# A change to a kernel

A Trainium2 kernel in raw Bass. Each change is traced through the code before it is run; then its result is given, and at the end why.

## The inputs

From the reference program:

~~~python
D_MODEL = 1024
BATCH = 1
SEQ = 512
DEPTH = 2
DEC_BATCH = 8
DEC_SEQ = 4
PAST_LEN = 1024
PAGE_SIZE = 128
N_MIXERS = 2
N_NSA = (DEPTH + 1) // 2
N_ML = DEPTH // 2
NSA_HEADS = 16
NSA_KV_HEADS = 4
NSA_HPG = NSA_HEADS // NSA_KV_HEADS
HEAD_DIM = D_MODEL // NSA_HEADS
CMP_LEN = 32
CMP_STRIDE = 16
CMP_HID = HEAD_DIM
SEL_BLK = 64
SEL_TOPK = 16
WINDOW = 512
Q_BLK = 128
FORCE_BONUS = 1e4
NSA_Q_W = NSA_HEADS * HEAD_DIM
NSA_KV_W = NSA_KV_HEADS * HEAD_DIM
NSA_IN = NSA_Q_W + 6 * NSA_KV_W + 3 * NSA_HEADS
ML_HEADS = 8
ML_DQK = D_MODEL // (2 * ML_HEADS)
ML_DV = D_MODEL // ML_HEADS
ML_CHUNK = 64
ML_QK_W = ML_HEADS * ML_DQK
ML_V_W = ML_HEADS * ML_DV
ML_IN = 2 * ML_QK_W + 2 * ML_V_W + 2 * ML_HEADS
D_FF = 4 * D_MODEL
CONV_W = 3
RMS_EPS = 1e-6
MASK_NEG = -1e30
kernel_name = "nsa_mlstm_hybrid_decode_step"
~~~

The reference program's inputs, by name, type and shape:

~~~text
x_prompt: float32 [1, 512, 1024]
x_sample: float32 [8, 4, 1024]
cache_nsa_kv: float32 [1, 80, 128, 4, 4, 64]
cache_nsa_win: float32 [1, 8, 512, 2, 4, 64]
state_mlstm_C: float32 [1, 8, 8, 128, 64]
state_mlstm_n: float32 [1, 8, 8, 64]
state_mlstm_m: float32 [1, 8, 8]
state_ffn_conv: float32 [2, 8, 2, 8192]
page_table: int32 [8, 8]
norm_g: float32 [2, 4, 1024]
w_nsa_in: float32 [1, 1024, 2608]
w_nsa_out: float32 [1, 1024, 1024]
w_cmp1: float32 [1, 2, 32, 64, 64]
w_cmp2: float32 [1, 2, 64, 64]
cmp_pos: float32 [1, 32, 2, 64]
w_ml_in: float32 [1, 1024, 3088]
b_ml_gate: float32 [1, 2, 8]
ml_head_norm: float32 [1, 1024]
w_ml_out: float32 [1, 1024, 1024]
w_ffn_up: float32 [2, 1024, 8192]
ffn_conv_w: float32 [2, 3, 8192]
ffn_conv_b: float32 [2, 8192]
w_ffn_down: float32 [2, 4096, 1024]
~~~

## The kernel

This version passes the check below. Parts that the changes do not touch are left out, as marked.

~~~python
from contextlib import ExitStack
import concourse.bass as bass
import numpy as np
from concourse import mybir
F32 = mybir.dt.float32
I32 = mybir.dt.int32
ALU = mybir.AluOpType
ACT = mybir.ActivationFunctionType
AX = mybir.AxisListType.X
P = 128
D = 1024
KT = D // P
# ... lines 13 to 15 left out
T = SEQ + SMP
# ... lines 17 to 26 left out
NCMP, NCMP_P = 63, 31
# ... lines 28 to 33 left out
SLOT = KT * 256
def tables():
    t, at = {}, {}
    t["ident"] = np.eye(P)
# ... lines 38 to 40 left out
    tq = (np.arange(4)[None, :, None] * P + p[:, None, None]) - (16 * np.arange(NCMP_P) + 31)[None, None, :]
    t["negc"] = np.where(tq >= 0, -tq, NEG).reshape(P, 4 * NCMP_P)
# ... lines 43 to 122 left out
        return M_MOG + 2 * (k - W_ML - 8 + 1)
    return M_MO + 2 * (k - W_MO + 1)
def loaded(k):
    return 16 * (k // RING + Q_LOADS + (AO_LOADS - 1 if k >= W_AO else 0))
def trunk(nc, A, O, at, n_const):
    ctx = ExitStack()
    with ctx:
        def sb(name, width, dt=F32, rows=P):
            return ctx.enter_context(nc.sbuf_tensor(name, [rows, width], dt))
        def sem(name):
            return ctx.enter_context(nc.semaphore(name))
        PS = ctx.enter_context(nc.psum_tensor("PS", [P, 8, 512], F32))
        XT = sb("XT", KT * T)[:, :].rearrange("p (k t) -> p k t", k=KT)
        HTF = sb("HT", KT * T)
        HT = HTF[:, :].rearrange("p (k t) -> p k t", k=KT)
        OT = HT
        CONST = sb("CONST", n_const)
        ring = sb("ring", RING * SLOT)
        R = ring[:, :].rearrange("p (s k c) -> p s k c", s=RING, k=KT)
        NG = sb("NG", 64)
        CW = sb("CW", 384)
        CB = sb("CB", 128)
        HN = sb("HN", 8)
        POS = sb("POS", 32)
        WG = sb("WG", KT * 64)[:, :].rearrange("p (k c) -> p k c", k=KT)
        ones = sb("ones", P)
        eps = sb("eps", 1)
        turn = sb("turn", 4)
        RT = sb("RT", T)
        RR = sb("RR", T)
        PT_I = sb("PT_I", PAGES * NB, I32, 1)
        ARENA = 30900
        arena = sb("arena", ARENA)
        def const(name, dims=None, **kw):
            c, rows, n = at[name]
            ap = CONST[0:rows, c:c + n]
            return ap.rearrange(dims, **kw) if dims else ap
        ident = CONST[:, at["ident"][0]:at["ident"][0] + P]
        def area(start):
            place = [start]
            def take(size, dims=None, rows=P, **kw):
                c = place[0]
                place[0] += size
                assert place[0] <= ARENA, place[0]
                ap = arena[0:rows, c:c + size]
                return ap.rearrange(dims, **kw) if dims else ap
            take.place = place
            return take
        ZT = arena[:, ARENA - KT * T:ARENA].rearrange("p (k t) -> p k t", k=KT)
        SQ = arena[:, 0:KT * T].rearrange("p (k t) -> p k t", k=KT)
        a = area(0)
        KVP = a(4 * KVW, "p (i c) -> p i c", i=4)
        KVS = a(KVW)
        QT = a(KT * T, "p (n t) -> p n t", n=KT)
        KTS = a(4 * T, "p (r g t) -> p r g t", r=2, g=2)
        g_at = a.place[0]
        G = a(5 * 48, "p (i c) -> p i c", i=5)
        GS = a(NB * 3, "p (b c) -> p b c", b=NB)
        W1 = a(2 * 8 * P, "p (c a m) -> p c a m", c=2, a=8)
        W2 = a(2 * HD, "p (c d) -> p c d", c=2)
        BP = a(8)
        CJ = a(16 * 256, "p (l c) -> p l c", l=8)
        ct_at = a.place[0]
        CT = a(3 * 512, "p (s g c j) -> p s g c j", s=3, g=4, c=2)
        T1 = a(512, "p (c g j) -> p c g j", c=2, g=4)
        T2 = a(512, "p (c g j) -> p c g j", c=2, g=4)
        GL = a(512, "p (c g j) -> p c g j", c=2, g=4)
        KCT = a(128, "p (g j) -> p g j", g=2)
        VC = a(256)
        scratch_at = a.place[0]
        B2 = a(2048, "p (s g c) -> p s g c", s=2, g=2)
        BC = a(496, "p (s g i j) -> p s g i j", s=2, g=2, i=4)
        SB = a(4 * 512, "p (s c) -> p s c", s=4)
        PTS = a(4 * 512, "p (s c) -> p s c", s=4)
# ... lines 197 to 202 stand in the diff
        RNG, RHN, RPOS = x_(128), x_(128), x_(256)
        RCW, RCB = x_(384, "p (i c) -> p i c", i=3), x_(128)
        f = area(0)
        YT = f(32 * T, "p (k t) -> p k t", k=32)
        U = f(4 * 562, "p (s c) -> p s c", s=4)
        CV = f(4 * 560, "p (s c) -> p s c", s=4)
        UB = f(64 * 16, "p (c r) -> p c r", c=64)
        UL = f(64 * 18, "p (c r) -> p c r", c=64)
        free0 = f.place[0]
        assert free0 + 2476 <= ARENA - KT * T
        quad = lambda ap: ap.rearrange("p (k t) -> p k t", t=HALF)
        WS = [arena[:, free0:free0 + 1536].rearrange("p (s k c) -> p s k c", s=3, k=4),
              CONST[:, P:P + 1536].rearrange("p (s k c) -> p s k c", s=3, k=4)]
        XS = arena[:, ARENA - KT * T:ARENA - KT * T + 12 * HALF].rearrange("p (s k t) -> p s k t", s=3, k=4)
        z0_ = ARENA - KT * T + 12 * HALF
        P1T = [RT[:, 0:HALF], RT[:, HALF:T]]
        Q7T = [RR[:, 0:HALF], RR[:, HALF:T]]
        Q5T = [arena[:, z0_:z0_ + HALF], arena[:, z0_ + HALF:z0_ + 2 * HALF]]
        u0_ = 32 * T
        YS2 = [quad(arena[:, u0_ + i * 4 * HALF:u0_ + (i + 1) * 4 * HALF]) for i in range(4)]
        YS3 = [quad(HTF[:, i * 4 * HALF:(i + 1) * 4 * HALF]) for i in range(4)]
        YS4 = [[(0, quad(arena[:, u0_ + 16 * HALF:u0_ + 20 * HALF]))],
               [(0, quad(ring[:, SLOT:SLOT + 4 * HALF]))],
               [(0, quad(ring[:, SLOT + 4 * HALF:SLOT + 7 * HALF])),
                (3, quad(arena[:, free0 + 1536:free0 + 1536 + HALF]))],
               [(0, quad(arena[:, free0 + 1536 + HALF:free0 + 1536 + 3 * HALF])),
                (2, quad(CONST[:, P + 1536:P + 1536 + 2 * HALF]))]]
        def y_sum4(kg, k):
            for k0, ap in YS4[kg][::-1]:
                if k >= k0:
                    return ap[:, k - k0, :]
        SI = arena[0:16, KT * T:KT * T + 8192]
        SO = arena[0:18, KT * T:KT * T + 8192]
        YR = arena[:, 13000:13000 + 5 * D].rearrange("p (i c) -> p i c", i=5)
        NP2 = NB // 2
        SELV = [ring[:, b * 2048:(b + 1) * 2048].rearrange("p (g c) -> p g c", g=PAGES) for b in range(2)]
        SELK = [ring[:, (2 + b) * 2048:(3 + b) * 2048].rearrange("p (g c) -> p g c", g=PAGES) for b in range(2)]
        s_ = area(0)
        WBK = [s_(1024, "p (i c) -> p i c", i=4) for _ in range(2)]
        WBV = [s_(1024, "p (i c) -> p i c", i=4) for _ in range(2)]
        SPT = s_(15 * P, "p (j r) -> p j r", j=15)
        assert s_.place[0] <= 4 * KVW
        CJR = ring[:, 0:4096].rearrange("p (l c) -> p l c", l=8)
        def rows_at(n, b):
            return CJ if b == 0 else (CJR if n == 0 else QT[:, :, 0:SEQ])
        KTW = [KTS[:, b, :, 0:SEQ] for b in range(2)]
        s_ = area(scratch_at)
        KTB = [s_(2048, "p (g t) -> p g t", g=2) for _ in range(2)]
        SP_ = s_(1664)
        QB = s_(4 * ROWS, "p (b g r) -> p b g r", b=2, g=2)
        KC2 = [KCT, s_(128, "p (g j) -> p g j", g=2)]
        VC2 = [VC, s_(256)]
        SST, SE = s_(12), s_(60)
        PCN, AT = arena[:, g_at:g_at + 64], arena[:, g_at + 64:g_at + 64 + P]
        OP = CONST[:, P:P + 256]
        m_ = area(0)
        QM = m_(4 * T, "p (n t) -> p n t", n=4)
        KM = m_(4 * T, "p (n t) -> p n t", n=4)
        VA = m_(5 * MLH * (DV + 1), "p (i h v) -> p i h v", i=5, h=MLH)
        OS = m_(KT * T, "p (k t) -> p k t", k=KT)
        NUM = m_(2 * MLH * (DV + 1), "p (s h v) -> p s h v", s=2, h=MLH)
        KW = m_(5 * 512, "p (i h d) -> p i h d", i=5, h=MLH)
        SQH = arena[:, m_.place[0]:m_.place[0] + MLH * DV].rearrange("p (h v) -> p h v", h=MLH)
        IG, LF, BB, MS_, R1, C1, WI, EM = (m_(T, rows=MLH) for _ in range(8))
        RD = m_(512, "p (s c) -> p s c", rows=MLH, s=2)
        EX = m_(512, "p (s h t) -> p s h t", s=2, h=2)
        SM = m_(512, "p (s h t) -> p s h t", s=2, h=2)
        TK = m_(120, "p (i q h) -> p i q h", i=5, q=3)
        DCB = m_(96, "p (h g) -> p h g", h=MLH)
        CS = m_(8 * (DV + 1), "p (n g v) -> p n g v", n=4, g=2)
        MST = m_(8 * 8, "p (q h) -> p q h", q=8)
        MP, DC, GB, DCT = m_(12, rows=MLH), m_(12, rows=MLH), m_(2, rows=MLH), m_(8, rows=MLH)
        DD = m_(96, "p (h g) -> p h g", rows=MLH, h=MLH)
        CT0 = m_(MLH * 4 * (DV + 1), "p (h q v) -> p h q v", h=MLH, q=4)
# ... lines 277 to 321 left out
        s_stg, s_qk, s_tt, s_nm, s_ex, s_sc, s_tp, s_te, s_pv, s_ot, s_nc = (
            sem(n) for n in ("s_stg", "s_qk", "s_tt", "s_nm", "s_ex", "s_sc", "s_tp", "s_te", "s_pv", "s_ot", "s_nc"))
# ... lines 324 to 359 left out
        def unit_width(br, i):
            return NCMP_P if br == 0 else (i + 1) * P
# ... lines 362 to 424 left out
                    sp.wait_ge(s_jp, TURN["a", n, 0, 7] + 1)
                    chunks(n + 1, 0, after[0])
                if n >= 1:
                    sp.wait_ge(s_spv, 2 * n)
                else:
                    sp.wait_ge(s_jp, TURN["a", 0, 1, 7] + 1)
                for b in range(2):
                    selected(SELV[b], 768, pages[b], s_slv[b])
                if after:
                    sp.wait_ge(s_jp, TURN["a", n, 1, 7] + 1)
                    chunks(n + 1, 1, after[1])
                pages = after
        def nsa_pe(pe):
            mm, tr = nc.tensor.matmul, nc.tensor.transpose
            def compress(first, e8, e1, ready):
                ready()
                for a_ in range(8):
                    if not (first and a_ < 2):
                        pe.wait_ge(s_cte, e8 + a_ - 1)
                    elif a_ == 0:
                        pe.wait_ge(s_tke, 5)
                    turn_rows(a_)
                    if a_ >= 1:
                        first_layer(e8, a_ - 1)
                first_layer(e8, 7)
            def turn_rows(a_):
                for gp in range(2):
                    for c in range(2):
                        q = 2 * gp + c
                        last = tr(PS[:, a_ % 2, q * P:(q + 1) * P],
                                  CJ[:, a_, c * 256 + gp * P:c * 256 + (gp + 1) * P], ident)
                last.then_inc(s_ctp, 1)
            def first_layer(e8, a_):
                pe.wait_ge(s_cte, e8 + a_ + 1)
                for c in range(2):
                    last = mm(PS[:, 2 + c, 0:256], W1[:, c, a_, :], CT[:, a_ % 3, :, c, :],
                              start=(a_ == 0), stop=(a_ == 7))
                last.then_inc(s_cm, 1)
            def second_layer(e1):
                pe.wait_ge(s_gl, e1 + 1)
                for g2 in range(2):
                    mm(PS[64 * g2:64 * g2 + 64, 3, 0:2 * NCMP], W2[0:HD, 0, :], GL[0:HD, 0, g2:4:2, 0:NCMP],
                       start=True, stop=True)
                for g in range(4):
                    last = mm(PS[0:NCMP, 3, 128 + g * HD:128 + (g + 1) * HD], GL[0:HD, 1, g, 0:NCMP], W2[0:HD, 1, :],
                              start=True, stop=True)
                last.then_inc(s_kc, 1)
            def prompt_ready():
                pe.wait_ge(s_cjp, 16)
            pe.wait_ge(s_w1, 192)
            pe.wait_ge(s_tke, 5)
            for c in range(2):
                for a_ in range(8):
                    last = mm(PS[:, 4, 2 * c:2 * c + 2], W1[:, c, a_, :], POS[:, 16 * c + a_:16 * c + 16:8],
                              start=(a_ == 0), stop=(a_ == 7))
            last.then_inc(s_bp, 1)
            compress(True, 0, 0, prompt_ready)
            second_layer(0)
            pe.wait_ge(s_kce, 1)
            def scores(p):
                n, i, br = PAIRS[p]
                w = unit_width(br, i)
                if p >= 2:
                    pe.wait_ge(s_tt, 2 * (p - 1))
                for g2 in range(2):
                    rows = slice(64 * g2, 64 * g2 + 64)
                    key = KCT[rows, n // 4, 0:w] if br == 0 else KTS[rows, br - 1, n // 4, 0:w]
                    mm(PS[:, 2 * (p % 2) + g2, 0:w], QT[rows, n, i * P:(i + 1) * P], key, start=True, stop=True)\
                        .then_inc(s_qk, 1)
            def turn_probs(p):
                n, i, br = PAIRS[p]
                for g2 in range(2):
                    u = 2 * p + g2
                    pe.wait_ge(s_sc, u + 1)
# ... lines 499 to 508 stand in the diff
                gp = n // 4
                if p % 12 == 0 and n >= 2:
                    pe.wait_ge(s_ot, n - 1)
                pe.wait_ge(s_te, 2 * p + 2)
                for k in range(1 if br == 0 else i + 1):
                    for g2 in range(2):
                        u = 2 * p + g2
                        out = PS[64 * g2:64 * g2 + 64, 6 + n % 2, i * P:(i + 1) * P]
                        if br == 0:
                            last = mm(out, VC[0:NCMP_P, gp * P + 64 * g2:gp * P + 64 * g2 + 64],
                                      PTS[0:NCMP_P, u % 4, 0:P], start=True, stop=False)
                        else:
                            c0 = 256 + 512 * br + gp * P + 64 * g2
                            last = mm(out, KVP[:, k, c0:c0 + 64], PTS[:, u % 4, k * P:(k + 1) * P],
                                      start=False, stop=(br == 2 and k == i))
                last.then_inc(s_pv, 1)
            for p in range(NP + 3):
                if p < NP:
                    scores(p)
                if 2 <= p < NP + 2:
                    turn_probs(p - 2)
                if p >= 3:
                    values(p - 3)
            pe.wait_ge(s_ot, 8)
            def turn_ready(k):
                if k >= 2:
                    pe.wait_ge(s_jd, TURN_D[k - 2])
                    pe.wait_ge(s_ja, TURN_A[k - 2])
            def copied(k):
                pe.wait_ge(s_jd, TURN_D[k])
                pe.wait_ge(s_ja, TURN_A[k])
            def turn_chunk(n, b, a_):
                k = TURN["a", n, b, a_]
                if a_ == 0:
                    pe.wait_ge(s_cjl[b], 128 * (n + 1))
                turn_ready(k)
                for gp in range(2):
                    for c in range(2):
                        q = 2 * gp + c
                        last = tr(PS[:, k % 2, q * P:(q + 1) * P],
                                  rows_at(n, b)[:, a_, c * 256 + gp * P:c * 256 + (gp + 1) * P], ident)
                last.then_inc(s_jp, 1)
            def hidden(n, b, a_):
                copied(TURN["a", n, b, a_])
                if a_ == 0 and 2 * n + b > 0:
                    pe.wait_ge(s_jo, 2 * n + b)
                    if b == 0:
                        pe.wait_ge(s_kbd, n)
                        pe.wait_ge(s_kba, n)
                for c in range(2):
                    last = mm(PS[:, 2 + c, 0:256], W1[:, c, a_, :], CT[:, (16 * n + 8 * b + a_) % 3, :, c, :],
                              start=(a_ == 0), stop=(a_ == 7))
                last.then_inc(s_f1, 1)
            def turn_keys(n, b, q):
                k = TURN["k", n, b, q]
                if q < 4:
                    pe.wait_ge(s_slk[b], 128 * (n + 1))
                else:
                    pe.wait_ge(s_wbk[b], 16 * (n + 1))
                turn_ready(k)
                for j in range(4):
                    src = (SELK[b][:, 4 * (q % 2) + j, (q // 2) * P:(q // 2 + 1) * P] if q < 4
                           else WBK[b][:, j, (q - 4) * P:(q - 3) * P])
                    last = tr(PS[:, k % 2, j * P:(j + 1) * P], src, ident)
                last.then_inc(s_jp, 1)
            def sample_blocks(n):
                pe.wait_ge(s_gp, n + 1)
                for b in range(2):
                    rows = slice(64 * b, 64 * b + 64)
                    for g2 in range(2):
                        mm(PS[64 * g2:64 * g2 + 64, 2 + b, 0:2 * NCMP], W2[rows, 0, :], GL[rows, 0, g2:4:2, 0:NCMP],
                           start=True, stop=True)
                    for g in range(4):
# ... lines 582 to 620 left out
            def turn_window(p):
# ... lines 622 to 624 left out
                for j in range(4):
                    last = tr(PS[:, k % 2, j * P:(j + 1) * P], SP_[:, 1056 + j * P:1056 + (j + 1) * P], ident)
# ... lines 627 to 629 left out
                tr(PS[0:SMP, k % 2, 0:P], SP_[:, 1568:1600], ident)
                tr(PS[0:NCMP, k % 2, P:2 * P], SP_[:, 1600:1663], ident).then_inc(s_jp, 1)
            def turn_selected(p):
                pe.wait_ge(s_ssc, 3 * p + 3)
                for hf in range(2):
                    k = TURN["t", p, hf]
                    turn_ready(k)
                    for j in range(4):
                        last = tr(PS[:, k % 2, j * P:(j + 1) * P], SP_[:, (4 * hf + j) * P:(4 * hf + j + 1) * P], ident)
# ... lines 639 to 641 left out
                tr(PS[0:SMP, k % 2, 0:P], SP_[:, 1024:1056], ident).then_inc(s_jp, 1)
# ... lines 643 to 668 left out
            def turn_heads(p):
# ... lines 670 to 672 left out
                for gp in range(2):
                    last = tr(PS[:, k % 2, gp * P:(gp + 1) * P], OP[:, gp * P:(gp + 1) * P], ident)
# ... lines 675 to 727 left out
        def nsa_act(act):
# ... lines 729 to 747 left out
            for p in range(NP + 2):
                if p >= 2:
                    n, i, br = PAIRS[p - 2]
                    w = unit_width(br, i)
                    for g2 in range(2):
# ... lines 753 to 755 left out
                        act.wait_ge(s_tp, e + 1)
                        if br == 0:
                            copy(PTS[0:NCMP_P, e % 4, 0:P], PS[0:NCMP_P, 4 + g2, 0:P]).then_inc(s_te, 1)
                        else:
                            copy(PTS[:, e % 4, 0:w], PS[:, 4 + g2, 0:w]).then_inc(s_te, 1)
                if p < NP:
                    n, i, br = PAIRS[p]
                    w = unit_width(br, i)
                    for g2 in range(2):
                        u = 2 * p + g2
                        if p >= 3:
                            act.wait_ge(s_tp, u - 5)
                        act.wait_ge(s_tt, u + 1)
                        nc.scalar.activation(PB[:, u % 6, 0:w], SB[:, u % 4, 0:w], ACT.Exp, scale=-1.0,
# ... lines 770 to 833 left out
                    probs_copy(TURN["w", p], 8)
                    chunk_copy(n, 0, 6)
                    chunk_copy(n, 0, 7)
                else:
                    probs_copy(TURN["w", p], 8)
                    exps(p, 2, 1)
                probs_copy(TURN["t", p, 0], 0)
                act.wait_ge(s_spv, 2 * p + 2)
                copy(OP, PS[:, 6, 0:256]).then_inc(s_oc, 1)
                if more:
                    second_batch(n, p)
                else:
                    heads_copy(p)
        def nsa_dve(dve, chain):
            v = nc.vector
            def compress(first, e8, e1):
                for a_ in range(0, 8, 2):
                    dve.wait_ge(s_ctp, e8 + a_ + 1)
                    if not (first and a_ < 3):
                        dve.wait_ge(s_cm, e8 + a_ - 2)
                    if not (first and a_ == 0):
                        dve.wait_ge(s_cte, e8 + a_)
                    for g2, dst, src in turned(a_, a_ % 2):
                        last = v.tensor_copy(dst, src)
                    last.then_inc(s_cte, 1)
                joined(e8, e1)
            def joined(e8, e1):
                dve.wait_ge(s_cm, e8 + 8)
                for c in range(2):
                    last = v.tensor_copy(T1[0:HD, c, :, 0:NCMP],
                                         PS[HD:P, 2 + c, 0:256].rearrange("p (g j) -> p g j", g=4)[:, :, 1:64])
                last.then_inc(s_t1, 1)
                dve.wait_ge(s_t1, e1 + 1)
                for c in range(2):
                    last = v.tensor_tensor(T2[0:HD, c, :, 0:NCMP],
                                           PS[0:HD, 2 + c, 0:256].rearrange("p (g j) -> p g j", g=4)[:, :, 0:NCMP],
                                           T1[0:HD, c, :, 0:NCMP], ALU.add)
                last.then_inc(s_t2, 1)
            def blocks(e1):
                dve.wait_ge(s_kc, e1 + 1)
                v.tensor_copy(KCT[:, :, 0:NCMP], PS[:, 3, 0:2 * NCMP].rearrange("p (g j) -> p g j", g=2))
                v.tensor_copy(VC[0:NCMP, :], PS[0:NCMP, 3, 128:384]).then_inc(s_kce, 1)
            dve.wait_ge(s_bp, 1)
            v.tensor_copy(BP[0:HD, 4:6], PS[HD:P, 4, 1:4:2])
            chain.link(v.tensor_copy(BP[HD:P, 4:6], PS[0:HD, 4, 0:4:2]))
            v.tensor_tensor(BP[0:HD, 0:2], PS[0:HD, 4, 0:4:2], BP[0:HD, 4:6], ALU.add)
            v.tensor_tensor(BP[HD:P, 0:2], PS[HD:P, 4, 1:4:2], BP[HD:P, 4:6], ALU.add).then_inc(s_bpe, 1)
            compress(True, 0, 0)
            blocks(0)
            dve.wait_ge(s_ge, 5)
            dve.wait_ge(s_kce, 1)
            slopes = const("slopes")
            fc = Chain(dve, s_nc)
            def bias_tables(n):
                for g2 in range(2):
                    sl = slopes[:, 2 * n + g2:2 * n + g2 + 1]
                    v.tensor_scalar(B2[:, n % 2, g2, :], const("negd"), sl, None, ALU.mult)
                    last = v.tensor_scalar(BC[:, n % 2, g2].rearrange("p i j -> p (i j)"), const("negc"), sl, None,
                                           ALU.mult)
                last.then_inc(s_stg, 1)
            def biased(p):
                n, i, br = PAIRS[p]
                w = unit_width(br, i)
                if p % 12 == 0:
                    dve.wait_ge(s_stg, n + 1)
                for g2 in range(2):
                    u = 2 * p + g2
                    if p >= 2:
                        dve.wait_ge(s_ex, u - 3)
                    dve.wait_ge(s_qk, u + 1)
                    v.memset(turn[0:1, 2 * (p % 2) + g2:2 * (p % 2) + g2 + 1], 0.0)
                    bias = BC[:, n % 2, g2, i, :] if br == 0 else B2[:, n % 2, g2, (3 - i) * P:512]
                    v.tensor_tensor_reduce(out=SB[:, u % 4, 0:w], in0=PS[:, 2 * (p % 2) + g2, 0:w], in1=bias,
                                           scale=-1.0, scalar=-FLOOR, op0=ALU.add, op1=ALU.min,
# ... lines 908 to 914 stand in the diff
                    fc.link(v.tensor_scalar(st[:, 1, :], st[:, 1, :], 1e-30, None, ALU.max))
                fc.link(v.reciprocal(st[:, 2, :], st[:, 1, :]))
# ... lines 917 to 924 stand in the diff
            bias_tables(0)
            for p in range(NP + 1):
                if p < NP:
                    biased(p)
                if p >= 1:
                    weighed(p - 1)
                if p % 12 == 6 and p // 12 < 7:
                    bias_tables(p // 12 + 1)
                if p % 12 == 4 and p > 12 and p < NP:
                    heads_out(p // 12 - 1)
            heads_out(7)
            chain.link(v.memset(QB, 0.0))
            dve.wait_ge(s_gsi, 128)
            fc = Chain(dve, s_sc2)
            def chunk_copy(n, b, a_):
                k = TURN["a", n, b, a_]
                if turn_engines(("a", n, b, a_)) == "A":
                    return
                dve.wait_ge(s_jp, k + 1)
                t = 16 * n + 8 * b + a_
                if t >= 3:
                    dve.wait_ge(s_f1, t - 2)
                for g2, dst, src in turned_pair(t, k % 2):
                    if g2 == 1:
                        last = v.tensor_copy(dst, src)
                last.then_inc(s_jd, 1)
            def key_copy(n, b, q):
                k = TURN["k", n, b, q]
                dve.wait_ge(s_jp, k + 1)
                dst = KTB[b][:, q // 2, 0:512] if q < 4 else KTW[b][:, 0, :]
                v.tensor_copy(dst, PS[:, k % 2, :]).then_inc(s_jd, 1)
            def queries(p):
                if p >= 1:
                    dve.wait_ge(s_sqk, 3 * p)
                for gp in range(2):
                    for g2 in range(2):
                        g = 2 * gp + g2
                        rows = slice(64 * g2, 64 * g2 + 64)
                        dst = QB[rows, :, gp, :].rearrange("p b (s g h) -> p g h b s", s=NS, g=4)[:, g]
                        src = QT[rows, 4 * gp:4 * gp + 4, SEQ + 8 * p:SEQ + 8 * p + 8]
                        last = v.tensor_copy(dst, src.rearrange("p h (b s) -> p h b s", b=2))
                last.then_inc(s_qb, 1)
            def batch_joined(n, b):
                dve.wait_ge(s_f1, 16 * n + 8 * b + 8)
                rows, other = (slice(0, HD), slice(HD, P))[::1 - 2 * b]
                part = lambda r, a, z: PS[r, 2:4, 0:256].rearrange("p c (g j) -> p c g j", g=4)[:, :, :, a:z]
                now, later = (T1[rows, :, :, 0:56], T1[rows, :, :, 56:NCMP])
                if b == 0:
                    v.tensor_copy(now, part(other, 8, 64))
                    v.tensor_copy(later, part(other, 1, 8)).then_inc(s_jt, 1)
                    dve.wait_ge(s_jt, 2 * n + b + 1)
                    last = v.tensor_tensor(T2[rows, :, :, 0:NCMP], part(rows, 0, NCMP), T1[rows, :, :, 0:NCMP], ALU.add)
                else:
                    v.tensor_copy(T1[rows, :, :, 0:NCMP], part(other, 0, NCMP)).then_inc(s_jt, 1)
                    dve.wait_ge(s_jt, 2 * n + b + 1)
                    v.tensor_tensor(T2[rows, :, :, 0:56], part(rows, 8, 64), now, ALU.add)
                    last = v.tensor_tensor(T2[rows, :, :, 56:NCMP], part(rows, 1, 8), later, ALU.add)
                last.then_inc(s_jo, 1)
            def heads_copy(p):
                k = TURN["o", p]
                dve.wait_ge(s_jp, k + 1)
                for gp in range(2):
                    last = v.tensor_copy(*head_rows(p, gp, 0, k % 2))
                last.then_inc(s_jd, 1)
            def second_batch(n, heads_of):
                chunk_copy(n, 1, 0)
                for a_ in range(8):
                    if a_ == 3 and heads_of is not None:
                        heads_copy(heads_of)
                    if a_ % 2 == 0:
                        key_copy(n, a_ // 4, a_ % 4)
                    if a_ < 7:
                        chunk_copy(n, 1, a_ + 1)
                queries(n)
# ... lines 999 to 1008 left out
            def share(p, r, br):
# ... lines 1010 to 1012 left out
                v.tensor_scalar(SP_[:, c0:c0 + w], SP_[:, c0:c0 + w], SST[:, 4 * br + 3:4 * br + 4],
                                GS[:, p, br:br + 1], ALU.mult, ALU.mult).then_inc(s_ssc, 1)
# ... lines 1015 to 1023 left out
            def sample_shares(p):
# ... lines 1025 to 1027 left out
                v.tensor_scalar(PCN[:, 0:NCMP], SP_[:, 1600:1663], SST[:, 3:4], None, ALU.mult).then_inc(s_pcn, 1)
                dve.wait_ge(s_pcn, p + 1)
                v.tensor_scalar(SP_[:, 1600:1663], PCN[:, 0:NCMP], GS[:, p, 0:1], None, ALU.mult).then_inc(s_ssc, 1)
            def sample_select(p):
# ... lines 1032 to 1035 left out
                fc.link(v.scalar_tensor_tensor(out=SE[:, 20:37], in0=SE[:, 0:17], scalar=SE[:, 17:18],
                                               in1=const("rank"), op0=ALU.is_le, op1=ALU.mult))
                fc.link(v.tensor_reduce(SE[:, 18:19], SE[:, 20:37], AX, ALU.max))
                fc.link(v.tensor_scalar(SE[:, 40:57], SE[:, 20:37], SE[:, 18:19], NEG, ALU.is_equal, ALU.mult))
# ... lines 1040 to 1110 left out
        def ml_pe(pe):
            mm, tr = nc.tensor.matmul, nc.tensor.transpose
            pe.wait_ge(s_wg, 32)
            pe.wait_ge(s_soe, 16)
            for g in range(2):
                for k in range(KT):
                    if g == 0:
                        pe.wait_ge(s_nrm, 32 + k + 1)
                    for hf in range(2):
                        last = mm(PS[0:MLH, 2 * g + hf, 0:HALF], WG[:, k, 48 + 8 * g:56 + 8 * g],
                                  HT[:, k, hf * HALF:(hf + 1) * HALF], start=(k == 0), stop=(k == KT - 1))
            last.then_inc(s_mm, 1)
            def chunk(bank, r, mc):
                for k in range(KT):
                    for hf in range(2):
                        last = mm(PS[:, bank + hf, 0:HALF], R[:, r, k, mc * P:(mc + 1) * P],
                                  HT[:, k, hf * HALF:(hf + 1) * HALF], start=(k == 0), stop=(k == KT - 1))
# ... lines 1128 to 1136 left out
            for m in range(10):
# ... lines 1138 to 1146 left out
                for k in range(KT):
                    last = mm(PS[0:rows, m % 4, :], HT[:, k, t0:t0 + rows], R[:, r0:r0 + 2, k, :],
                              start=(k == 0), stop=(k == KT - 1))
# ... lines 1150 to 1160 left out
            for i, (t0, rows) in enumerate(TILES):
                for q, row in enumerate((WI, EM, LF)):
                    tr(PS[0:rows, 0, 24 * i + 8 * q:24 * i + 8 * q + 8], row[:, t0:t0 + rows], ident[0:8, 0:8])
            tr(PS[0:NB, 1, 128:136], DC[:, 4:12], ident[0:8, 0:8])
# ... lines 1165 to 1167 left out
            for i, (t0, rows) in enumerate(TILES):
                if i >= 2:
                    pe.wait_ge(s_kwv, i - 1)
                for n in range(4):
                    last = tr(PS[0:rows, 2 + i % 2, n * P:(n + 1) * P], KM[:, n, t0:t0 + rows], ident)
# ... lines 1173 to 1176 left out
            idn = ident[0:8, 0:8]
# ... lines 1178 to 1187 left out
            tr(PS[:, 3, 0:32], NR, ident[0:32, 0:32]).then_inc(s_n0t, 1)
            for h in range(MLH):
                if h >= 2:
                    pe.wait_ge(s_c0e, h - 1)
                for q in range(4):
                    last = tr(PS[:, h % 2, q * P:(q + 1) * P],
                              C0[:, h, 2 * q:2 * q + 2, :].rearrange("p b d -> p (b d)"), ident)
# ... lines 1195 to 1217 left out
            def turn_tile(j):
# ... lines 1219 to 1223 left out
                for h in range(MLH):
                    last = tr(PS[:, 6 + h // 4, (h % 4) * P:(h % 4) * P + rows], NUM[0:rows, j % 2, h, 0:DV],
                              ident[0:rows, 0:rows])
# ... lines 1227 to 1275 left out
            for h2 in range(2):
                rows = slice(64 * h2, 64 * h2 + 64)
                for n in range(4):
                    last = tr(PS[:, h2, n * DQK:(n + 1) * DQK], CS[rows, n, h2, 0:DV], ident[rows, rows])
# ... lines 1280 to 1350 left out
        def ml_dve(dve, chain):
# ... lines 1352 to 1363 left out
            chain.link(v.tensor_tensor_scan(BB, EM, LF, 0.0, ALU.mult, ALU.add))
# ... lines 1365 to 1377 left out
            for view, a_, b_, n, w in ((tiles, 0, 4, 4, P), (sample, 4, 12, NB, NS)):
                tt(view(WI), view(R1), MP[:, a_:b_].unsqueeze(2).to_broadcast([MLH, n, w]), ALU.add)
                chain.link(tt(view(LF), view(C1), DC[:, a_:b_].unsqueeze(2).to_broadcast([MLH, n, w]), ALU.add))
# ... lines 1381 to 1388 left out
            tt(DD, DC.unsqueeze(1).to_broadcast([MLH, MLH, 12]),
               ident[0:8, 0:8].unsqueeze(2).to_broadcast([MLH, MLH, 12]), ALU.mult).then_inc(s_cst2, 1)
# ... lines 1391 to 1397 left out
            for i, (t0, rows) in enumerate(TILES):
                dve.wait_ge(s_ktm, i + 1)
                tt(KW[0:rows, i], PS[0:rows, 2 + i % 2, :].rearrange("p (h d) -> p h d", h=MLH),
                   TK[0:rows, i, 2, :].unsqueeze(2).to_broadcast([rows, MLH, DQK]), ALU.mult).then_inc(s_kwv, 1)
# ... lines 1402 to 1417 left out
            def spread(h):
                if h >= 2:
                    dve.wait_ge(s_cu, h - 1)
                tt(KB[0:SMP, h % 2], KW[0:SMP, 4, h, :].unsqueeze(1).to_broadcast([SMP, NB, DQK]), own, ALU.mult)\
                    .then_inc(s_kb, 1)
            dve.wait_ge(s_mex, 1)
            for h2 in range(2):
                last = tt(SMS[:, h2:8:2, :], EXS[:, h2:8:2, :],
                          PS[0:SMP, 4 + h2, 256:384].rearrange("p (h t) -> p h t", h=4), ALU.mult)
# ... lines 1427 to 1435 left out
            def norm_heads(j):
# ... lines 1437 to 1439 left out
                st = MST[0:rows]
                chain.link(v.scalar_tensor_tensor(out=st[:, 0, :], in0=num[:, :, DV], scalar=-1.0,
                                                  in1=num[:, :, DV], op0=ALU.mult, op1=ALU.max))
                tt(st[:, 0, :], st[:, 0, :], TK[0:rows, i, 1, :], ALU.max)
                for h in range(MLH):
                    last = v.tensor_tensor_reduce(out=SQH[0:rows, h, :], in0=num[:, h, 0:DV], in1=num[:, h, 0:DV],
                                                  scale=1.0, scalar=0.0, op0=ALU.mult, op1=ALU.add,
                                                  accum_out=st[:, 1, h:h + 1])
                chain.link(last)
                chain.link(v.reciprocal(st[:, 2, :], st[:, 0, :]))
                chain.link(tt(st[:, 3, :], st[:, 1, :], st[:, 2, :], ALU.mult))
                tt(st[:, 3, :], st[:, 3, :], st[:, 2, :], ALU.mult).then_inc(s_ms, 1)
                dve.wait_ge(s_mrt, j + 1)
                chain.link(v.reciprocal(st[:, 5, :], st[:, 4, :]))
                chain.link(tt(st[:, 6, :], st[:, 5, :], st[:, 2, :], ALU.mult))
                tt(num[:, :, 0:DV], num[:, :, 0:DV], st[:, 6, :].unsqueeze(2).to_broadcast([rows, MLH, DV]), ALU.mult)\
                    .then_inc(s_hv, 1)
            def gated(j):
# ... lines 1458 to 1460 left out
                for h in range(MLH):
                    v.scalar_tensor_tensor(out=OT[:, h, t0:t0 + rows],
                                           in0=PS[:, 6 + h // 4, (h % 4) * P:(h % 4) * P + rows],
                                           scalar=HN[:, h:h + 1], in1=OS[:, h, t0:t0 + rows],
                                           op0=ALU.mult, op1=ALU.mult).then_inc(s_mo, 1)
            norm_heads(0)
            for h in range(MLH):
                chain.link(tt(C0[:, h], C0[:, h], DCB[:, h, 4:12].unsqueeze(2).to_broadcast([P, NB, DQK]), ALU.mult))
# ... lines 1469 to 1472 left out
            chain.link(tt(N0, N0, DCT.unsqueeze(2).to_broadcast([NB, MLH, DQK]), ALU.mult))
# ... lines 1474 to 1492 left out
            for u in range(16):
# ... lines 1494 to 1500 left out
                for h2 in range(2):
                    rows = slice(64 * h2, 64 * h2 + 64)
                    ps = PS[rows, 2 + u % 2, 260:260 + W129]
                    if c:
                        last = v.scalar_tensor_tensor(out=CS[rows, n, h2, :], in0=CS[rows, n, h2, :],
                                                      scalar=DCB[rows, 2 * n + h2, c:c + 1], in1=ps,
                                                      op0=ALU.mult, op1=ALU.add)
# ... lines 1508 to 1513 left out
                tt(SM[:, u % 2, 0], EX[:, u % 2, 0], PS[:, u % 2, 256:384], ALU.mult)
                tt(SM[:, u % 2, 1], EX[:, u % 2, 1], PS[:, 4 + u % 2, 384:512], ALU.mult).then_inc(s_md2, 1)
# ... lines 1516 to 1521 left out
        def ml_pool(pool):
            g = nc.gpsimd
            pool.wait_ge(s_row, 1)
            for w in range(17):
# ... lines 1526 to 1533 left out
                g.tensor_tensor(RD[:, w % 2, :].rearrange("p (h t) -> p h t", h=k),
                                R1[:, t0:t0 + n].unsqueeze(1).to_broadcast([MLH, k, n]),
                                ident[0:8, hs].unsqueeze(2).to_broadcast([MLH, k, n]), ALU.mult).then_inc(s_rd, 1)
# ... lines 1537 to 1576 left out
        w_dn = [A["w_ffn_down"][i].rearrange("(g k p) c -> g p k c", p=P, k=KT) for i in range(DEPTH)]
# ... lines 1578 to 1658 left out
        def _(pe):
            mm, tr = nc.tensor.matmul, nc.tensor.transpose
            def arrived(k):
                pe.wait_ge(s_w[k % RING], loaded(k))
            def setup():
                pe.wait_ge(s_x, 48)
                for g in range(10):
# ... lines 1666 to 1669 left out
                    for q in range(4):
                        k = 4 * hf + q
                        last = tr(PS[:, g % 8, q * 128:q * 128 + rows], XR[0:rows, i, k * P:(k + 1) * P],
                                  ident[0:rows, 0:rows])
# ... lines 1674 to 1676 left out
                tr(PS[:, 2, 0:64], RNG[0:64, :], ident[0:64, 0:64])
                tr(PS[:, 2, 64:72], RHN[0:8, :], ident[0:8, 0:8])
                for c in range(2):
                    last = tr(PS[:, 2, 72 + 16 * c:88 + 16 * c],
                              RPOS[0:16, c * P:(c + 1) * P], ident[0:16, 0:16])
                last.then_inc(s_xp, 1)
                pe.wait_ge(s_xe, 4)
                for q in range(3):
                    tr(PS[:, 3, q * 128:(q + 1) * 128], RCW[:, q, :], ident)
                tr(PS[:, 3, 384:512], RCB[:, :], ident).then_inc(s_xp, 1)
            def norm_sum(idx):
# ... lines 1688 to 1693 left out
                for c in range(1 if gathered else 4):
                    if not gathered:
                        pe.wait_ge(s_sq, 4 * idx + c + 1)
                    for k in (2 * c, 2 * c + 1):
                        for hf in range(2):
                            last = mm(PS[:, hf, 0:HALF], ones[:, :], SQ[:, k, hf * HALF:(hf + 1) * HALF],
                                      start=(k == 0), stop=(k == (1 if gathered else KT - 1)))
                last.then_inc(s_ss, 1)
            def chunk(bank, lhs, src, normed=None):
                for k in range(KT):
                    if normed is not None:
                        pe.wait_ge(s_nrm, normed + k + 1)
                    for hf in range(2):
                        last = mm(PS[:, bank + hf, 0:HALF], lhs(k), src[:, k, hf * HALF:(hf + 1) * HALF],
                                  start=(k == 0), stop=(k == KT - 1))
                return last
            def project():
                for n in range(8):
# ... lines 1712 to 1716 left out
                    chunk(2 * (n % 4), lambda k: R[:, n // 2, k, (n % 2) * P:(n % 2 + 1) * P], HT,
# ... lines 1718 to 1720 left out
                for pr in range(3):
# ... lines 1722 to 1724 left out
                    for i, (t0, rows) in enumerate(TILES):
                        if m >= 8:
                            pe.wait_ge(s_kve, m - 7)
                        for k in range(KT):
                            last = mm(PS[0:rows, m % 8, :], HT[:, k, t0:t0 + rows], R[:, r0:r0 + 2, k, :],
                                      start=(k == 0), stop=(k == KT - 1))
# ... lines 1731 to 1733 left out
                for i, (t0, rows) in enumerate(TILES):
                    pe.wait_ge(s_kve, m - 7)
                    for k in range(KT):
                        last = mm(PS[0:rows, m % 8, 0:48], HT[:, k, t0:t0 + rows], WG[:, k, 0:48],
                                  start=(k == 0), stop=(k == KT - 1))
# ... lines 1739 to 1742 left out
                for br in range(2):
                    for gp in range(2):
                        for i in range(4):
                            last = tr(PS[:, m % 8, i * P:(i + 1) * P],
                                      KVP[:, i, 512 * (br + 1) + gp * P:512 * (br + 1) + (gp + 1) * P], ident)
                        last.then_inc(s_tk, 1)
                        m += 1
                for br in range(2):
                    for gp in range(2):
                        q = 2 * br + gp
                        last = tr(PS[:, m % 8, q * SMP:(q + 1) * SMP],
                                  KVS[0:SMP, 512 * (br + 1) + gp * P:512 * (br + 1) + (gp + 1) * P],
                                  ident[0:SMP, 0:SMP])
# ... lines 1756 to 1766 left out
            def ffn(l):
                pe.wait_ge(s_sil, 16 * (l + 1))
                for g in range(2):
                    for c in range(32):
                        cc = 32 * g + c
                        last = tr(PS[:, 2 + g, c * 16:(c + 1) * 16], SI[:, cc * P:(cc + 1) * P], ident[0:16, 0:16])
# ... lines 1773 to 1779 left out
                b11 = lambda k: HT[:, k, 0:HALF]
                b21 = lambda k: HT[:, 4 + k, 0:HALF]
                b22 = lambda k: HT[:, 4 + k, HALF:T]
                t1 = lambda k: HT[:, k, HALF:T]
# ... lines 1784 to 1871 left out
            def state_rows(l):
                pe.wait_ge(s_ul, 64 * (l + 1))
                for g in range(16):
                    if g >= 6:
                        pe.wait_ge(s_soe, 16 * l + g - 5)
                    for c in range(4):
                        last = tr(PS[0:18, 2 + g % 6, c * P:(c + 1) * P], UL[:, 4 * g + c, :], ident)
                    last.then_inc(s_sop, 1)
            def turn_back():
                pe.wait_ge(s_nrm, 60)
                pe.wait_ge(s_soe, 32)
                for g in range(10):
# ... lines 1884 to 1889 left out
                    for q in range(4):
                        last = tr(PS[0:rows, g % 8, q * P:(q + 1) * P], XT[:, 4 * hf + q, t0:t0 + rows], ident)
# ... lines 1892 to 1912 left out
        def _(act):
# ... lines 1914 to 1928 left out
            def project():
# ... lines 1930 to 1935 left out
                for i, (t0, rows) in enumerate(TILES):
                    act.wait_ge(s_mm, M_GATE + i + 1)
                    nc.scalar.activation(G[0:rows, i, :], PS[0:rows, (15 + i) % 8, 0:48], ACT.Sigmoid).then_inc(s_ge, 1)
# ... lines 1939 to 2023 left out
        def _(dve):
# ... lines 2025 to 2040 left out
            def scaled(idx, src, dst, add):
# ... lines 2042 to 2056 left out
                for k in range(KT):
                    g = NG[:, 8 * idx + k:8 * idx + k + 1]
                    ins = v.scalar_tensor_tensor(out=dst[:, k, :], in0=src[:, k, :], scalar=g, in1=RR[:, :],
                                                 op0=ALU.mult, op1=ALU.mult)
# ... lines 2061 to 2068 left out
                if add:
                    join(KT - 1)
# ... lines 2071 to 2109 left out
            def token_sums(l):
                dve.wait_ge(s_nrm, 8 * (3 + 4 * l))
                b11, b12, b21, b22 = HT[:, 0:4, 0:HALF], HT[:, 0:4, HALF:T], HT[:, 4:8, 0:HALF], HT[:, 4:8, HALF:T]
# ... lines 2113 to 2130 left out
            def ffn(l):
                cw = CW[:, :].rearrange("p (l j c) -> p l j c", l=2, j=3)
                rest = HALF - SMP
                def second_half(dst, a_, b_):
                    tt(dst[:, 2 + HALF:2 + SEQ], a_[:, 0:rest], b_[:, 0:rest], add)
                    part = lambda ap: ap[:, rest:HALF].rearrange("p (b s) -> p b s", b=NB)
                    return tt(dst[:, 514:562].rearrange("p (b s) -> p b s", b=NB)[:, :, 2:6], part(a_), part(b_), add)
# ... lines 2138 to 2162 left out
                def convolved(g):
                    u = FU * l + g
                    for tap in (1, 0):
                        for ag in range(2):
# ... lines 2167 to 2172 left out
                            v.scalar_tensor_tensor(out=c, in0=U[:, 2 * (g % 2) + ag, tap:tap + 560],
                                                   scalar=cw[:, l, tap, n:n + 1], in1=c, op0=ALU.mult, op1=ALU.add)\
                                .then_inc(s_cva if tap else s_cvd, 1)
                def gated(g):
# ... lines 2177 to 2180 left out
                    tt(y[:, 0:SEQ], ca[:, 0:SEQ], cg[:, 0:SEQ], ALU.mult)
                    tt(y[:, SEQ:T].rearrange("p (b s) -> p b s", b=NB),
                       ca[:, 512:560].rearrange("p (b s) -> p b s", b=NB)[:, :, 2:6],
                       cg[:, 512:560].rearrange("p (b s) -> p b s", b=NB)[:, :, 2:6], ALU.mult).then_inc(s_y, 1)
# ... lines 2185 to 2231 left out
            scaled(0, XT, HT, False)
# ... lines 2233 to 2238 left out
            scaled(2, XT, HT, False)
# ... lines 2240 to 2242 left out
            scaled(4, XT, HT, False)
# ... lines 2244 to 2247 left out
            scaled(6, XT, HT, False)
# ... lines 2249 to 2252 left out
        def _(pool):
# ... lines 2254 to 2271 left out
            pool.dma_start(gsc[:, :], G[0:SMP, 4, :]).then_inc(s_gso, 16)
# ... lines 2273 to 2338 left out
~~~

## The check

Each version is built for the chip and then run in the instruction-level simulator with its race detector on. The run must end, and the outputs must be finite and agree with the reference within bounds. A version can fail by a data race, a semaphore race, a deadlock, NaN or inf, wrong values, a read of memory that it has not written, or a refusal by the build. The simulator fills memory that was never written with NaN and refuses most reads of bytes that still belong to an earlier tile. The race detector takes semaphore waits and drains, with what follows from them, as order. Queue order serves between TensorE's matmuls and transposes, except in the row-tile case below; on another engine it does not order a compute instruction's write after an earlier compute instruction's read, whatever the distance. It also counts as data races, when nothing orders them, two engines on one PSUM bank and 32-partition quadrant, reads included; two matmuls from different row tiles of one tiling mode into one bank and quadrant; and two Pool instructions in which different Q7 cores both read or both write the same 16 partitions, the cores being counted from each operand's start partition. A wait on an engine's compute instruction covers its earlier compute instructions. Most reads of SBUF or PSUM bytes last written under another tensor's name are refused, padding included.

## Change 1, to the kernel above

~~~diff
--- before.py
+++ after.py
@@ -197,6 +197,7 @@
         ST = a(4 * 6, "p (s f g) -> p s f g", s=4, f=3)
         b_ = area(ct_at)
         PB = b_(6 * 512, "p (s c) -> p s c", s=6)
+        DG = HT[:, KT - 1, 0:4 * P].rearrange("p (s c) -> p s c", s=4)
         x_ = area(0)
         XR = x_(5 * D, "p (i c) -> p i c", i=5)
         x_ = area(12000)
@@ -499,10 +500,11 @@
                     if p >= 1:
                         pe.wait_ge(s_te, u - 1)
                     if br == 0:
-                        last = tr(PS[0:NCMP_P, 4 + g2, 0:P], PB[:, u % 6, 0:NCMP_P], ident)
+                        last = mm(PS[0:NCMP_P, 4 + g2, 0:P], PB[:, u % 6, 0:NCMP_P], DG[:, u % 4, :], start=True, stop=True)
                     else:
                         for k in range(i + 1):
-                            last = tr(PS[:, 4 + g2, k * P:(k + 1) * P], PB[:, u % 6, k * P:(k + 1) * P], ident)
+                            last = mm(PS[:, 4 + g2, k * P:(k + 1) * P], PB[:, u % 6, k * P:(k + 1) * P], DG[:, u % 4, :],
+                                      start=True, stop=True)
                     last.then_inc(s_tp, 1)
             def values(p):
                 n, i, br = PAIRS[p]
@@ -908,7 +910,6 @@
                                            accum_out=ST[:, p % 4, 0, g2:g2 + 1]).then_inc(s_tt, 1)
             def weighed(p):
                 n, i, br = PAIRS[p]
-                w = unit_width(br, i)
                 st = ST[:, p % 4]
                 dve.wait_ge(s_ex, 2 * p + 2)
                 if br == 0:
@@ -917,8 +918,10 @@
                 for g2 in range(2):
                     u = 2 * p + g2
                     c = 24 * (n // 4) + 12 * g2 + 3 * (n % 4) + br
-                    v.tensor_scalar(PB[:, u % 6, 0:w], PB[:, u % 6, 0:w], st[:, 2, g2:g2 + 1],
-                                    G[:, i, c:c + 1], ALU.mult, ALU.mult).then_inc(s_sc, 1)
+                    if p >= 2:
+                        dve.wait_ge(s_tp, u - 3)
+                    v.tensor_scalar(DG[:, u % 4, :], ident, st[:, 2, g2:g2 + 1], G[:, i, c:c + 1], ALU.mult, ALU.mult)\
+                        .then_inc(s_sc, 1)
             def heads_out(n):
                 dve.wait_ge(s_pv, 12 * (n + 1))
                 v.tensor_copy(OT[:, n, 0:SEQ], PS[:, 6 + n % 2, :]).then_inc(s_ot, 1)
~~~

### Trace

1. Hunks in order.
 - Hunk 1 adds `DG = HT[:, KT - 1, 0:4 * P]`, viewed as 4 slots of 128 fp32 columns in row block 7 of tensor HT.
 - Hunk 2 (`turn_probs`, TensorE) replaces the transposes by `mm(..., PB..., DG[:, u % 4, :], start=True, stop=True)`. It touches PS banks 4 and 5, PB slot `u % 6`, DG slot `u % 4`, and s_sc, s_te, s_tp.
 - Hunk 3 drops `w` in `weighed`.
 - Hunk 4 (VectorE) adds `dve.wait_ge(s_tp, u - 3)` for p >= 2. It then writes DG from `ident` times two pointer scalars instead of scaling PB in place, and still increments s_sc.

2. Shapes and legality. HT is viewed "p (k t)" with KT = 8 and T = 544, so the slice takes columns 0..511 of block 7, and `"p (s c)"` with s=4 gives 128 each. The matmul has stationary PB [128, 128] (or [128, 31]) and moving DG [128, 128]. Its output is [128, 128] or [31, 128], fp32 in one PSUM bank. Four k blocks fill 512 columns, exactly one bank. `tensor_scalar` reads SBUF and writes SBUF with two fp32 pointer scalars, the same pair as before. All of it is legal. No allocation is added.

3. Arithmetic. A matmul computes lhsT.T @ rhs, so out[key, q] = sum over r of PB[r, key] * DG[r, q]. DG is diagonal with st[q]*G[q], giving PB[q, key]*st[q]*G[q]. That is the transposed weighted probability which `values` consumed before through PTS. Orientation and scale agree.

4. Can the zeros off the diagonal meet an infinity? SB is -(score + bias), and the accumulator takes the minimum with `scalar=-FLOOR`. The printed Exp uses scale -1.0; its bias argument is left out. Those PB values already had to be finite for the old path, because every row was transposed and used. On branch 0 the sum is clamped by `1e-30 ... ALU.max`, so the reciprocal is at most about 1e30. Times a sigmoid this stays within fp32, and 0 * 1e30 is 0. A row with an empty compressed branch gives 0 * 1e30 = 0, as before. No NaN arises here.

5. Who owns HT block 7 before the first DG write? `scaled(0, XT, HT, False)` writes it and `project` on TensorE reads it, last in the gate matmuls `HT[:, k, t0:t0 + rows], WG[:, k, 0:48]`. VectorE runs `dve.wait_ge(s_ge, 5)` before `bias_tables(0)`. ScalarE's five Sigmoids each wait `s_mm, M_GATE + i + 1`, so the fifth follows the last gate matmul. The Trainium skill's TensorE page says matmuls complete in program order, so all earlier HT reads are finished too. The earlier HT writes are covered because the PE waited on them before reading. The first DG write is therefore ordered.

6. Does OT = HT collide during the loop? `heads_out(n)` writes `OT[:, n, 0:SEQ]`. For n = 0..6 these are blocks 0..6, disjoint from block 7. `heads_out(7)` runs after the loop and writes exactly DG's bytes. It first waits s_pv >= 96. There are 8*12 = 96 pairs, and the last s_pv increment comes from `values(95)`, issued after `turn_probs(95)`. Every DG read is complete by then. The final content of block 7 is the head output, and no later `weighed` writes over it. Sample columns 512..543 are outside DG. Uses of HT in the left-out lines cannot be checked.

7. DG slot reuse, by hand.
 - p = 0: u = 0, 1 write slots 0, 1. p = 1: u = 2, 3 write slots 2, 3. No previous tenant.
 - p = 2: u = 4 waits s_tp >= 1, meaning unit 0's matmuls are done, and slot 0 is free. u = 5 waits s_tp >= 2, slot 1.
 - p = 50: u = 100 waits 97, which unit 96 supplies; 96 % 4 = 0 = 100 % 4. Right.
 - p = 95: u = 191 waits 188, unit 187, slot 3. Right.
 Each wait orders both the write after the PE read and the write after VectorE's own older write.

8. Does the new wait close a cycle? `weighed(p)` first waits `s_ex, 2p + 2`. ScalarE's iteration p, before its exps, copies pair p-2 after `act.wait_ge(s_tp, e + 1)`, that is s_tp up to 2p-2. The new waits ask for 2p-3 and 2p-2. They are already implied by s_ex, so no new blocking edge appears. TensorE's turn_probs(p-2) needs s_sc from weighed(p-2), earlier on VectorE, and `scores(p)` needs s_tt 2(p-1), supplied by biased(p-2). No cycle. s_tp counts monotonically from one engine, so an extra waiter makes no semaphore race.

9. PB order now that VectorE no longer touches it. The matmul reads PB written by ScalarE. It waits `s_sc, u + 1`; that increment follows VectorE's `wait_ge(s_ex, 2 * p + 2)`. The chain ScalarE to VectorE to TensorE still carries the order. Reuse of slot u % 6 waits `s_tp, u - 5`, the completion of unit u-6. At u = 6 that is 1, unit 0. Closed.

10. Is removing `w` a NameError? The printed lines between it and the write do not use `w`; it appears only in the removed `tensor_scalar`. Lines 915 and 916 are the end of the clamp and the reciprocal, with no `w`.

11. Reads feeding DG. `st[:, 2]` comes from `fc.link(v.reciprocal(...))`, linked before use. `ident` came into CONST and VectorE has already waited on s_ctp, whose transposes read `ident`, and has read `slopes`. It is therefore ordered after the load. `G` is covered by s_ge. ST slot p % 4 is next rewritten from biased(p+4) on (field 0 there, field 2 in weighed(p+4) behind it on VectorE), and biased(p+4) waits s_ex >= 2p + 5. That implies ScalarE's iteration p+2, its s_tp wait of 2p+2, and hence s_sc for pair p. The DG write's read of ST is covered.

12. PSUM. Banks 4 and 5 receive several start=True matmuls to disjoint columns. Each clears the bank's written bits, but not data, and nothing accumulates there. The accumulating groups live in banks 6 and 7. The wait `s_te, u - 1` still guards the bank against ScalarE's copy of unit u-2: at u = 2 it asks for 1, unit 0. The matmuls use all 128 contraction rows, so they put no differing row tiles into these banks.

13. Rounding. fp32 products with a single nonzero term add only a small rounding beside the old transposes; the scale is formed first as st*G instead of PB*st. This is negligible against ordinary bounds.

14. Weighing. No fault was reached. The riskiest new access is DG living in HT block 7. It is closed at the start by `dve.wait_ge(s_ge, 5)`, on reuse by `dve.wait_ge(s_tp, u - 3)`, and at the end by `dve.wait_ge(s_pv, 12 * (n + 1))`. The remaining doubt is an unseen use of HT or a tolerance surprise. The forecast is a pass.

Verdict before the run: it passes the check (chance of passing: 90 in 100).

### Result

The version passed the check. It also gave the right result on a Trainium2 chip.

## Why change 1 passed

A near version failed with a data race:

~~~text
RaceCondition: Single-core race (core 0)
WRITE(arena) without proper synchronization with prior op WRITE(arena) which is DVE instruction #90, but this WRITE is only synchronized with DVE instructions through #88.
Prior Instruction I-13980 : DVE TensorScalarPtr out=[dt.float32@arena_set+26676:[[30900, 128], [1, 128]]] in=[dt.float32@CONST_set:[[2854, 128], [1, 128]], dt.float32@arena_set+30853:[[30900, 128], [1, 1]], dt.float32@arena_set+14220:[[30900, 128], [1, 1]]] op0=AluOpType.mult reverse0=False op1=AluOpType.mult reverse1=False apply_transpose=False is_tensor_scalar_addr=False is_scalar_tensor_tensor=False is_tensor_tensor_scan=False negate_second_output=False  update:S[s_sc]++1
[cut]
~~~

From that version to this one:

~~~diff
--- before.py
+++ after.py
@@ -198,6 +198,5 @@
         b_ = area(ct_at)
         PB = b_(6 * 512, "p (s c) -> p s c", s=6)
-        b_ = area(ARENA - KT * T)
-        DG = b_(6 * P, "p (s c) -> p s c", s=6)
+        DG = HT[:, KT - 1, 0:4 * P].rearrange("p (s c) -> p s c", s=4)
         x_ = area(0)
         XR = x_(5 * D, "p (i c) -> p i c", i=5)
@@ -502,8 +501,8 @@
                         pe.wait_ge(s_te, u - 1)
                     if br == 0:
-                        last = mm(PS[0:NCMP_P, 4 + g2, 0:P], PB[:, u % 6, 0:NCMP_P], DG[:, u % 6, :], start=True, stop=True)
+                        last = mm(PS[0:NCMP_P, 4 + g2, 0:P], PB[:, u % 6, 0:NCMP_P], DG[:, u % 4, :], start=True, stop=True)
                     else:
                         for k in range(i + 1):
-                            last = mm(PS[:, 4 + g2, k * P:(k + 1) * P], PB[:, u % 6, k * P:(k + 1) * P], DG[:, u % 6, :],
+                            last = mm(PS[:, 4 + g2, k * P:(k + 1) * P], PB[:, u % 6, k * P:(k + 1) * P], DG[:, u % 4, :],
                                       start=True, stop=True)
                     last.then_inc(s_tp, 1)
@@ -920,5 +919,7 @@
                     u = 2 * p + g2
                     c = 24 * (n // 4) + 12 * g2 + 3 * (n % 4) + br
-                    v.tensor_scalar(DG[:, u % 6, :], ident, st[:, 2, g2:g2 + 1], G[:, i, c:c + 1], ALU.mult, ALU.mult)\
+                    if p >= 2:
+                        dve.wait_ge(s_tp, u - 3)
+                    v.tensor_scalar(DG[:, u % 4, :], ident, st[:, 2, g2:g2 + 1], G[:, i, c:c + 1], ALU.mult, ALU.mult)\
                         .then_inc(s_sc, 1)
             def heads_out(n):
~~~

The riskiest choice is where `DG` lives. Columns 0 to 511 of `HT` block 7 are free during the loop, as far as the printed lines show. `dve.wait_ge(s_ge, 5)` puts the first write after the gate matmuls, and `heads_out(7)` rewrites the block only after `s_pv` reaches 96.

The near version placed `DG` at `ARENA - KT * T` = 26548. Its printed offsets fit an `ST` base of 30848: 30853 is slot 0, field 2, `g2` = 1. Counting back, `PTS` starts at 28800, `SB` at 26752 and `BC` at 26256. `DG` at 26548 to 27315 therefore lay over `BC` and `SB`. The named write, at 26676, is `DG` slot 1 for u = 1. It covers the end of `BC` and the first 52 columns of `SB` slot 0.

The message cuts off the later write. It is likely VectorE's own `SB` write in `biased(2)`, u = 4. Its order reaches only #88, likely the linked reciprocal before the two `DG` writes.

The deciding rule is the check's: queue order alone does not order these VectorE writes. `DG = HT[:, KT - 1, 0:4 * P]` removes the overlap. The added `dve.wait_ge(s_tp, u - 3)` guards slot reuse, though `s_ex` already implies it.

The trace in hindsight. Steps 5, 6 and 7 decided it: first use after `s_ge`, last use before `heads_out(7)` at `s_pv` 96, and reuse at `s_tp` u - 3. Recounted, these hold, as do step 8's 2p-3 and 2p-2 and step 11's 2p + 5. Steps 6 and 8 rested partly on left-out lines: other uses of `HT`, and the definition of `e` in the ScalarE copies. The pass settles the doubts about hidden `HT` uses in the simulated run and about tolerance. The chip run also gave right results.

To carry over. When a change gives a new scratch buffer a place inside an existing tensor, compute its column range against every view live in that phase. Then check the first write, each slot's reuse and the next owner's write for a semaphore path, even when all are on VectorE.
